# A change to a kernel

A Trainium2 kernel in raw Bass. Each change is traced through the code before it is run; then its result is given, and at the end why.

## The inputs

From the reference program:

~~~python
D_MODEL = 1024
BATCH = 1
SEQ = 256
DEPTH = 2
CHUNK = 64
Q_BLOCK = 128
HEAD_DIM = 64
N_HEADS_TOTAL = D_MODEL // HEAD_DIM
N_HEADS_B = N_HEADS_TOTAL // 4
N_HEADS_A = (N_HEADS_TOTAL - N_HEADS_B) // 2
N_HEADS_C = N_HEADS_TOTAL - N_HEADS_A - N_HEADS_B
DIFF_QK_DIM = HEAD_DIM // 2
DIFF_V_DIM = HEAD_DIM
WIDTH_A = N_HEADS_A * HEAD_DIM
WIDTH_B = N_HEADS_B * DIFF_V_DIM
WIDTH_C = N_HEADS_C * HEAD_DIM
B_QK_WIDTH = N_HEADS_B * 2 * DIFF_QK_DIM
D_MIX = WIDTH_A + WIDTH_B + WIDTH_C
IN_COLS = 3 * WIDTH_A + 2 * B_QK_WIDTH + WIDTH_B + 3 * WIDTH_C
LEFT_CHUNKS = 8
BAND = (LEFT_CHUNKS + 1) * CHUNK
REL_CLIP = 128
D_FF = 2816
NORM_EPS = 1e-6
NEG_INF = -1e30
FFN_RESIDUAL_WEIGHT = 0.5
MEM_LEN = 256
NSA_HEADS = 8
NSA_GROUPS = 2
NSA_HEAD_DIM = 64
CMP_BLOCK = 32
CMP_STRIDE = 16
CMP_HIDDEN = 4 * NSA_HEAD_DIM
SEL_BLOCK = 64
N_SEL = 16
WINDOW = 512
NSA_QBLOCK = 64
FORCE_SCORE = 1e4
GLA_HEADS = 4
GLA_HEAD_DK = 64
GLA_HEAD_DV = 128
GLA_RANK = 16
GLA_TAU = 16.0
def setup_inputs(seed=0):
    out = dict(first_inputs(seed))
    for name, value in second_inputs(seed + 1).items():
        if name != "x":
            out[name + "_2"] = value
    return out
def setup_inputs(seed=0):
    import zlib
    import numpy as np
    out = dict(_drawn_inputs(seed))
    spreads = {}
    factors = {'diff_lambda_q1': 3.687,
     'diff_lambda_k1': 8.0,
     'mem_2': 2.956,
     'ln_mix_2': 8.0,
     'b_merge_2': 8.0,
     'nsa_q_norm_2': 8.0,
     'nsa_k_norm_2': 8.0,
     'cmp_pe_2': 30.772,
     'gla_b_gate_2': 8.0,
     'gla_norm_2': 8.0,
     'mem_norm_2': 8.0,
     'mem_w_kv_2': 2.824,
     'mem_q_norm_2': 8.0,
     'mem_k_norm_2': 8.0,
     'ln_mlp_2': 5.934}
    for name, (base, spread) in spreads.items():
        noise = np.random.default_rng([zlib.crc32(name.encode()), seed]).standard_normal(out[name].shape)
        drawn = base * np.exp(spread * noise) if base else spread * noise
        out[name] = jnp.asarray(drawn.astype(out[name].dtype))
    for name, factor in factors.items():
        out[name] = (out[name] * factor).astype(out[name].dtype)
    return out
~~~

## The kernel

This version passes the check below. Parts that the changes do not touch are left out, as marked.

~~~python
import math
from collections import Counter
from contextlib import ExitStack
from dataclasses import dataclass
from typing import Any
import numpy as np
import concourse.bass as bass
from concourse import mybir
F32 = mybir.dt.float32
F32R = mybir.dt.float32r
I32 = mybir.dt.int32
ALU = mybir.AluOpType
ACT = mybir.ActivationFunctionType
AX = mybir.AxisListType
P = 128
S = 256
# ... lines 17 to 19 left out
L = 2
EPS = 1e-6
BIG = 1e30
HUGE = 3e38
# ... lines 24 to 31 left out
QKV_A, QKV_B, QKV_C = 768 + 1152, 0, 768
OUT_ORDER = (3, 4, 5, 6, 7, 0, 1, 2)
# ... lines 34 to 39 left out
LEVELS = (128, 64, 32, 16, 8, 4, 2, 1)
SCORE, TURNED, OUT = (4, 5), 6, 7
SEG = ((0, P), (P, S))
BLOCKS = (0, P, 2 * P)
HEAD_COL = {"stick": QKV_C, "band": QKV_A}
NSA_UNITS = 17
Y1_EVENT = {3: 1, 4: 1, 5: 2, 6: 3, 7: 4, 0: 5, 1: 6, 2: 7}
Y2_EVENT = {0: 1, 1: 2, 2: 3, 3: 4, 8: 5, 9: 6, 10: 7, 11: 8, 4: 9, 5: 9, 6: 10, 7: 10}
def mix1_order():
# ... lines 49 to 53 left out
    diff = [("qk", "diff")] + [("unit", "diff", t) for t in range(10)] + [("diff_norm", i) for i in range(3)]
    stick = [("qk", "stick")] + [("unit", "stick", t) for t in range(8)]
    band = [("qk", "band")] + [("unit", "band", t) for t in range(8)]
# ... lines 57 to 65 left out
    ready = lambda: sum(s in order for s in (("diff_norm", 2),)) + sum(
        ("unit", k, t) in order for k in ("stick", "band") for t in (3, 5, 7))
    for i, kt in enumerate(OUT_ORDER[:-4]):
# ... lines 69 to 81 left out
Y2_TILE = {2: 0, 1: 4, 0: 8}
BRANCHES = (2, 0, 1)
ROWS2 = {2: 0, 0: 0, 1: 4}
def mix2_work():
    windows, prep, mem, memory_in, gla, nsa = (
# ... lines 87 to 186 left out
def memory(nc, T, stack):
    def sb(name, shape, dtype=F32):
# ... lines 189 to 192 left out
    return Memory(
# ... lines 194 to 198 left out
        y_hi=sb("y_hi", [P, 12, S], F32R),
        y_lo=sb("y_lo", [P, 12, S], F32R),
        big=sb("big", [P, 12904]),
        memkv=sb("memkv", [P, MT, 1024]),
        soft=sb("soft", [P, 2, 2, 512]),
        qT=sb("qT", [P, 4, S]),
        kT=sb("kT", [P, 4, S]),
# ... lines 206 to 209 left out
        psum=stack.enter_context(nc.psum_tensor("psum", [P, 8, 512], F32)),
    )
class Views:
    def __init__(self, M):
        big, special, extra, consts, small = M.big, M.special, M.extra, M.consts, M.small
        at = [0]
# ... lines 216 to 224 left out
        self.causal = consts[:, 640:896]
# ... lines 226 to 247 left out
        self.z1 = tiles(big[:, 0:6144])
        self.post = [big[:, 6144 + 1024 * i:7168 + 1024 * i] for i in range(3)]
        self.band = big[:, 9216:10752].rearrange("p (h k) -> p h k", h=NA)
# ... lines 251 to 274 left out
        self.zz = tiles(big[:, 2048:2640])
# ... lines 276 to 318 left out
    def qk_jobs(self, kind, M):
# ... lines 320 to 322 left out
        if kind in HEAD_COL:
            col, scale = HEAD_COL[kind], -0.125 if kind == "band" else 0.125
# ... lines 325 to 340 left out
        slot, slot_hi = c % RING, c % RING_HI
# ... lines 342 to 415 left out
def in_mixer(c):
    block, at = divmod(c, PIECES1) if c < L * PIECES1 else divmod(c - L * PIECES1, PIECES2)
# ... lines 418 to 423 left out
        slot, slot_hi = c % RING, c % RING_HI
# ... lines 425 to 430 left out
def pe_program(M, V, sem):
    pe, psum, hi, lo = M.nc.tensor, M.psum, M.hi, M.lo
    h_hi, h_lo, y_hi, y_lo, soft, qT, kT = M.h_hi, M.h_lo, M.y_hi, M.y_lo, M.soft, M.qT, M.kT
    n = Counter()
    free = {0: None, 1: None, "turned": None, "out": None}
    def nxt(name, k=1):
        n[name] += k
        return n[name]
    def wait_free(bank):
        if free[bank]:
            pe.wait_ge(sem[free[bank][0]], free[bank][1])
# ... lines 442 to 445 left out
    def strip_piece(c, j, a_hi, a_lo, bank, feats=None):
        pe.wait_ge(sem["lo"], c + 1)
        slot, slot_hi = c % RING, c % RING_HI
# ... lines 449 to 458 left out
        slot, slot_hi = c % RING, c % RING_HI
# ... lines 460 to 464 left out
    def rows(c, kt, a_hi, a_lo, bank, start, stop=False):
# ... lines 466 to 477 left out
    def last_rows(c, kts, a_hi, a_lo, bank, turn, ylo={}):
# ... lines 479 to 485 left out
    def turned_tile(src, m, pairs, banks, ready, until):
        f = n["feats"]
        for pair in pairs:
            if ready == "x_in":
                pe.wait_ge(sem[f"x_in{m}"], 16)
            elif ready and pair % 2 == 0:
                pe.wait_ge(sem[ready], until + 2 * m + pair // 2 + 1)
            if m:
                pe.wait_ge(sem["xlo"], 8 * f + pair + 1)
# ... lines 495 to 511 left out
        slot, slot_hi = c % RING, c % RING_HI
# ... lines 513 to 539 left out
    def feed_forward(c, strips, gated, n0, turn_next):
# ... lines 541 to 547 left out
        def turn(s):
# ... lines 549 to 556 left out
            t.then_inc(sem["turned"], 1)
        def down(c, s):
            pe.wait_ge(sem["ylo"], s + 1)
            for i in range(kts):
                rows(c + i, (s - n0) % 2 * kts + i, y_hi, y_lo, 4, s == n0 and i == 0)
# ... lines 562 to 576 left out
        last_rows(c, order, y_hi, y_lo, 4, turn_next, {kts: n0 + strips} if gated else {})
        return c + 4
    def turn_qk(kind):
        for i, (src, col, count, _, _) in enumerate(V.qk_jobs(kind, M)):
            slot = i % 2
            wait_free(slot)
            for k in range(count):
                for m in range(MT):
                    t = pe.transpose(psum[:, SCORE[slot], k * S + m * P:k * S + m * P + P],
# ... lines 586 to 627 stand in the diff
            if u == 0:
                pe.wait_ge(sem["z1"], layer + 1)
                wait_free("out")
            for i in range(m + 1):
                t = pe.matmul(psum[:, OUT, (4 * m + h) * 64:(4 * m + h) * 64 + 64], soft[:, slot, 1, i * P:i * P + P],
# ... lines 633 to 647 stand in the diff
            wait_free("turned")
            pe.matmul(psum[:, TURNED, 0:384], V.tri, a, start=True, stop=False, skip_group_check=True)
# ... lines 650 to 663 stand in the diff
                i, j = step[1:]
                if i > 1 and j == 0:
                    pe.wait_ge(sem[f"z{i - 2}"], layer + 1)
                if i:
                    strip_piece(c0 + 4 * i + j, j, h_hi, h_lo, 2 * (i % 2))
            elif what == "qk":
                for i in {"diff": (0,), "stick": (1, 2, 3), "band": (3, 4, 5)}[step[1]]:
                    pe.wait_ge(sem[f"z{i}"], layer + 1)
                turn_qk(step[1])
                turned_qk[step[1]] = n["qk"]
# ... lines 674 to 699 stand in the diff
                pe.wait_ge(sem["ob"], layer + 1)
                wait_free("turned")
                for i in range(2):
# ... lines 703 to 706 left out
                free["turned"] = ("y1lo", nxt("y1lo"))
            elif what == "rows":
                i, kt = step[1:]
# ... lines 710 to 712 left out
                pe.wait_ge(sem["y1lo"], 7 * layer + Y1_EVENT[kt])
                rows(c0 + 24 + i, kt, y_hi, y_lo, 0, i == 0)
            elif what == "half":
                m, i = step[1:]
                kt = OUT_ORDER[-4:][i]
                pe.wait_ge(sem["y1lo"], 7 * layer + Y1_EVENT[kt])
                half_rows(c0 + 24 + KD - 4 + i, m, kt, y_hi, y_lo, 0, i == 3)
# ... lines 720 to 722 left out
    def mix2(layer, c0, turn_next):
# ... lines 724 to 726 left out
        ready_qk = {}
# ... lines 728 to 736 left out
        def mem_score(u):
            slot = u % 2
            pe.wait_ge(sem["qk"], ready_qk["mem"])
# ... lines 740 to 744 left out
            t.then_inc(sem["score"], 1)
            free[slot] = ("mn", nxt("mn", 2))
        def mem_out(u):
            slot = u % 2
            pe.wait_ge(sem["pt"], nxt("pt"))
# ... lines 750 to 757 left out
        def gla_score(hp, u):
            m, part = u // 2, u % 2
            toks = slice(m * P, m * P + P)
# ... lines 761 to 764 left out
            if u == 2:
                wait_free("turned")
                order = [(0, None)] + order + [(1, None)]
            for hh, i in order:
                half = slice(64 * hh, 64 * hh + 64)
                if i is None:
                    if hh:
                        pe.wait_ge(sem["rowtile"], nxt("rowtile"))
                    t = pe.matmul(psum[:, TURNED, hh * P:hh * P + P], V.decays[0][half, 0, 0:P], V.q_buf[half, 0, P:S],
                                  start=True, stop=True, skip_group_check=True)
                    if not hh:
                        t.then_inc(sem["rowtile"], 1)
# ... lines 777 to 782 left out
                t = pe.matmul(psum[:, SCORE[hh], i * P:i * P + P], lhsT, rhs, start=True, stop=True,
                              skip_group_check=True)
            t.then_inc(sem["score"], 1)
# ... lines 786 to 788 left out
        def gla_out(hp, m):
# ... lines 790 to 792 left out
            wait_free("turned")
            for hh in range(2):
# ... lines 795 to 797 left out
                if m:
                    t = pe.matmul(o, V.att_off[hh], V.gv[:, 0, h * P:h * P + P], start=False, stop=True,
                                  skip_group_check=True)
            t.then_inc(sem["go"], 1)
            free["turned"] = ("og", nxt("og"))
        def gla_step(i):
            if i == 0:
# ... lines 805 to 808 left out
                wait_free("turned")
# ... lines 810 to 821 left out
            elif i >= 6:
                pair = i - 6
# ... lines 824 to 827 left out
                for k in range(2):
                    for m in range(MT):
                        col = (2 * pair + k) * P
# ... lines 831 to 834 left out
        def nsa_step(i):
            h4 = V.hid[0].rearrange("p (k e n) -> p k e n", k=2, e=2)
            if i == 0:
                pe.wait_ge(sem["z_cmp"], layer + 1)
                wait_free("turned")
# ... lines 840 to 844 left out
            elif i == 2:
                pe.wait_ge(sem["cdve"], 8 * layer + 3)
                wait_free("turned")
# ... lines 848 to 851 left out
                free["turned"] = ("cdve", 8 * layer + 4)
            elif i == 4:
                pe.wait_ge(sem["cdve"], 8 * layer + 6)
                wait_free("turned")
                wait_free(0)
                pe.transpose(psum[:, TURNED, 64:96], V.kb, V.ident[0:32, 0:32])
                for e in range(2):
                    t = pe.matmul(psum[:, SCORE[0], 0:64], V.hid_rep[:, e, :], V.w2[:, 1, e, :], start=e == 0,
                                  stop=e == 1)
                t.then_inc(sem["cpe"], 1)
                free["turned"] = free[0] = ("cdve", 8 * layer + 7)
            elif i == 6:
                pe.wait_ge(sem["rotated"], layer + 1)
                turn_qk("nsa")
                ready_qk["nsa"] = n["qk"]
        def nsa_score(u):
            if u == 0:
                pe.wait_ge(sem["qk"], ready_qk["nsa"])
                pe.wait_ge(sem["cdve"], 8 * layer + 8)
                wait_free(0)
                for m in range(MT):
                    for j in range(4):
                        t = pe.matmul(psum[:, SCORE[0], m * P + 32 * j:m * P + 32 * j + 32],
                                      qT[:, j, m * P:m * P + P], V.kbd, start=True, stop=True, skip_group_check=True)
# ... lines 876 to 884 stand in the diff
                wait_free("turned")
                for m in range(MT):
                    t = pe.transpose(psum[:, TURNED, m * P:m * P + P], V.pc[:, m * P:m * P + P], V.ident)
# ... lines 888 to 907 stand in the diff
            if what == "strip":
                i, j = step[1:]
                name = names[i]
                if j == 0:
                    evicted(i)
                a_hi, a_lo = (y_hi, y_lo) if name in ("mk", "mv") else (h_hi, h_lo)
# ... lines 914 to 922 left out
            elif what == "cmp":
# ... lines 924 to 929 left out
                for jj in range(4):
                    k = 4 * j + jj
                    t = pe.matmul(psum[32 * jj:32 * jj + 32, OUT, kv * 256:kv * 256 + 256],
# ... lines 933 to 936 left out
            elif what == "take_cmp":
                free["out"] = ("z_cmp", layer + 1)
            elif what == "windows":
# ... lines 940 to 943 left out
                for g in range(2):
                    for m in range(MT):
                        col = ((m * 2 + kv) * 2 + g) * 128
                        t = pe.transpose(psum[:, SCORE[kv], g * S + m * P:g * S + m * P + P],
                                         V.doubled[:, col:col + 128], V.ident)
                t.then_inc(sem["wt"], 1)
                free[kv] = ("wsum", nxt("wsum"))
            elif what == "mem" and step[1] == 8:
# ... lines 952 to 954 left out
                ready_qk["mem"] = n["qk"]
            elif what == "mem" and step[1] == 4:
                pe.wait_ge(sem["mkey"], layer + 1)
                turn_qk("mem_k")
            elif what == "mem_unit":
                t = step[1]
# ... lines 961 to 967 stand in the diff
                gla_step(step[1])
            elif what == "decay" and step[2] == 3:
                n["eb"] += 2
# ... lines 971 to 975 left out
                    gla_score(hp, t)
            elif what == "nsa":
# ... lines 978 to 989 stand in the diff
                    evicted(len(names) + 1)
                    evicted(len(names))
                if b == 0 and i == 0:
                    pe.wait_ge(sem["branch"], 4 * layer + 2)
                if b == 1 and i == 0:
                    for bank in (0, 1, "turned", "out"):
                        wait_free(bank)
                kt = Y2_TILE[b] + i
                pe.wait_ge(sem["y2lo"], 10 * layer + Y2_EVENT[kt])
                rows(piece[step], kt, y_hi, y_lo, ROWS2[b], i == 0, i == 3)
            elif what == "last_branch":
                kt = Y2_TILE[1] + 2
                pe.wait_ge(sem["y2lo"], 10 * layer + Y2_EVENT[kt + 1])
                last_rows(last_c, (kt, kt + 1), y_hi, y_lo, ROWS2[1], None)
# ... lines 1004 to 1031 left out
def act_program(M, V, sem, landed):
    act, psum, T = M.nc.scalar, M.psum, M.T
    y_hi, soft = M.y_hi, M.soft
    n = Counter()
    pturn = {0: None, 1: None}
    def nxt(name, k=1):
        n[name] += k
        return n[name]
# ... lines 1040 to 1050 left out
        slot, slot_hi = c % RING, c % RING_HI
# ... lines 1052 to 1061 left out
    def feature_tile(gain, out_hi, banks, m):
        toks = slice(m * P, m * P + P)
        for pair, bank in enumerate(banks):
            act.wait_ge(sem["xt"], 8 * n["feats"] + 4 * m + pair + 1)
# ... lines 1066 to 1114 left out
    def feed_forward(c, strips, gated, n0, rstd, once=None):
# ... lines 1116 to 1131 left out
        def turn(c, s):
            bank = 4 if s == n0 else 2
            out = y_hi[:, (s - n0) % 2 * kts:(s - n0) % 2 * kts + kts, :]
            act.wait_ge(sem["turned"], s + 1)
# ... lines 1136 to 1163 left out
    def exponentials(slot, segments):
        prob = soft[:, slot, 0, :]
        mn, total = V.stat[slot][0:2]
        for i, (col, width) in enumerate(segments):
            w = slice(col, col + width)
            act.wait_ge(sem["mn"], nxt("mn"))
            t = act.activation(prob[:, w], prob[:, w], ACT.Exp, scale=-1.0, bias=mn[:, i:i + 1],
                               accum_out=total[:, i:i + 1])
        t.then_inc(sem["exp"], 1)
    def high_part(out, src, done, name, scale=1.0):
        act.wait_ge(sem[done[0]], done[1])
        act.activation(out, src, ACT.Copy, scale=scale).then_inc(sem[name], 1)
# ... lines 1176 to 1179 left out
    def mix1(layer, c0, rstd):
        def stick_logs(u):
            slot = u % 2
            a = soft[:, slot, 0, 0:384]
            act.wait_ge(sem["score"], n["score"])
            if pturn[slot]:
                act.wait_ge(sem["pturn"], pturn[slot])
            own(act.activation(a, psum[:, SCORE[slot], 0:384], ACT.Abs))
            own(act.activation(a, a, ACT.Exp, scale=-1.0))
            act.activation(a, a, ACT.Ln, bias=1.0).then_inc(sem["exp"], 1)
        for step in mix1_order():
# ... lines 1191 to 1196 left out
            elif what == "take" and step[1] % 2:
# ... lines 1198 to 1200 left out
                take(V.z1[:, :, i * 512:i * 512 + 512], 2, V.scale, f"z{i}")
            elif what == "qk":
                turn_qk(step[1])
            elif what == "unit":
                kind, t = step[1:]
                units = 8 if kind == "diff" else 6
                if t < units:
                    n["score"] += 1
                    if kind == "stick":
                        stick_logs(t)
# ... lines 1211 to 1226 stand in the diff
                    act.activation(w, w, ACT.Exp).then_inc(sem["w"], 1)
            elif what == "diff_norm" and step[1] == 0:
                rsqrt(V.ob_cells)
            elif what == "diff_norm" and step[1] == 2:
                high_part(flat(y_hi[:, 3:5, :]), psum[:, TURNED, :], ("obt", layer + 1), "y1hi")
            elif what == "rows":
                round_piece(c0 + 24 + step[1] + AHEAD)
            elif what == "half" and step[1:] == (0, 0):
                round_piece(c0 + 24 + KD - 4 + AHEAD)
            elif what == "half" and step[1:] == (0, 3):
                rest = last_rows(c0 + 24 + KD - 4, 4, 0, True)
        return c0 + 24 + KD, rest
    def mix2(layer, c0, rstd):
# ... lines 1240 to 1265 left out
        def gla_step(i):
# ... lines 1267 to 1283 left out
            elif i >= 6:
                pair = i - 6
                kts = slice(4 + 2 * pair, 6 + 2 * pair)
                high_part(flat(y_hi[:, kts, :]), psum[:, SCORE[pair], :], ("gt", nxt("gt")), "y2hi", V.gla_gain)
        for step in mix2_order():
# ... lines 1289 to 1326 left out
            elif what == "mem_unit":
# ... lines 1328 to 1330 left out
                if 0 <= t - 2 < 4:
                    high_part(y_hi[:, Y2_TILE[2] + t - 2, :], psum[:, OUT, 0:S], ("o", nxt("o")), "y2hi")
            elif what == "gla":
                gla_step(step[1])
            elif what == "decay":
                hp, i = step[1:]
                if i in (1, 2):
                    e = V.decays[i - 1]
                    act.wait_ge(sem["diff"], nxt("diff"))
                    own(act.activation(e, e, ACT.Abs))
                    act.activation(e, e, ACT.Exp, scale=-1.0 / 16).then_inc(sem["decay"], 1)
            elif what == "nsa":
# ... lines 1343 to 1352 left out
                elif i == 6:
                    turn_qk("nsa")
            elif what == "nsa_unit":
                t = step[1]
# ... lines 1357 to 1368 stand in the diff
                round_piece(piece[step] + AHEAD)
            elif what == "gate":
                b = step[1]
# ... lines 1372 to 1432 left out
def dve_program(M, V, sem):
    dve, psum, x = M.nc.vector, M.psum, M.x
    y_hi, y_lo, soft = M.y_hi, M.y_lo, M.soft
    n = Counter()
    prob_used = {0: None, 1: None}
    pt_used = {0: None, 1: None}
    def nxt(name, k=1):
        n[name] += k
        return n[name]
    def wait_used(table, slot):
        if table[slot]:
            dve.wait_ge(sem[table[slot][0]], table[slot][1])
# ... lines 1445 to 1455 left out
    def variance(cells, width):
        ss = cells[0]
        dve.tensor_scalar(ss, ss, 1.0 / width, EPS, ALU.mult, ALU.add).then_inc(sem["var"], 1)
# ... lines 1459 to 1461 left out
    def feature_tile(gain, out_hi, out_lo, banks, m):
        toks = slice(m * P, m * P + P)
        for pair, bank in enumerate(banks):
# ... lines 1465 to 1490 left out
    def row_add(bank, m):
# ... lines 1492 to 1495 left out
        for half in range(2):
            w = slice(512 * half, 512 * half + 512)
            dve.scalar_tensor_tensor(x[:, m, w], psum[:, bank + 2 * m + half, :], y, x[:, m, w], ALU.mult,
                                     ALU.add).then_inc(sem["x"], 1)
# ... lines 1500 to 1506 left out
    def add_plain(bank, m, done):
        dve.wait_ge(sem[done[0]], done[1])
        for half in range(2):
            w = slice(512 * half, 512 * half + 512)
            dve.tensor_tensor(x[:, m, w], x[:, m, w], psum[:, bank + 2 * m + half, :], ALU.add).then_inc(sem["x"], 1)
    def feed_forward(c, strips, gated, n0, rstd, gain, once=None):
# ... lines 1513 to 1515 left out
        col = width if gated else 0
        def product(s):
            bank = 2 if s == n0 + 1 else 0
            dve.wait_ge(sem["silu"], s + 1)
            if s:
                dve.wait_ge(sem["turned"], s)
            if s == n0:
                dve.wait_ge(sem["rstd"], rstd)
            for m in range(MT):
                t = dve.scalar_tensor_tensor(prod_s[:, m, :], psum[:, bank + m, col:col + width], V.scale[:, m:m + 1],
                                             act_s[:, m, :], ALU.mult, ALU.mult)
            t.then_inc(sem["prod"], 1)
        def low(s):
            bank = 4 if s == n0 else 2
            kt = slice((s - n0) % 2 * kts, (s - n0) % 2 * kts + kts)
            dve.wait_ge(sem["yhi"], s + 1)
            dve.tensor_tensor(flat(y_lo[:, kt, :]), flat(psum[:, bank:bank + kts // 2, :]), f32(flat(y_hi[:, kt, :])),
# ... lines 1533 to 1543 left out
            return c, add_norm(gain, 4)
        add_plain(4, 0, ("f", f))
        return c, lambda: add_plain(4, 1, ("used", c))
# ... lines 1547 to 1560 stand in the diff
        dve.wait_ge(sem["exp"], nxt("exp"))
        own(dve.reciprocal(inverse[:, 0:len(segments)], total[:, 0:len(segments)]))
        for i, (col, width) in enumerate(segments):
            w = slice(col, col + width)
            t = dve.tensor_scalar(prob[:, w], prob[:, w], inverse[:, i:i + 1], gates[i] if gates else None, ALU.mult,
                                  ALU.mult if gates else ALU.bypass)
        t.then_inc(sem["prob"], 1)
    def take_turned(slot, width):
        dve.wait_ge(sem["pturn"], nxt("pturn"))
        prob_used[slot] = ("pturn", n["pturn"])
        wait_used(pt_used, slot)
        dve.tensor_copy(soft[:, slot, 1, 0:width], psum[:, TURNED, 0:width]).then_inc(sem["pt"], 1)
# ... lines 1573 to 1576 left out
    def mix1(layer, c0, rstd):
# ... lines 1578 to 1580 left out
        def score(kind, u):
            if kind == "stick":
                n["score"] += 1
            elif kind == "diff":
# ... lines 1585 to 1593 stand in the diff
                normalise(slot, SEG, None)
            elif kind == "diff":
                h, m = u // 2, u % 2
                keys = (m + 1) * P
                prob = soft[:, slot, 0, :]
# ... lines 1599 to 1605 left out
                dve.scalar_tensor_tensor(prob[:, 0:keys], prob[:, S:S + keys], V.c_ratio[slot][:, 0:1],
                                         prob[:, 0:keys], ALU.mult, ALU.add).then_inc(sem["prob"], 1)
            else:
                zt, a = psum[:, SCORE[slot], 0:384], soft[:, slot, 0, 0:384]
                dve.wait_ge(sem["exp"], nxt("exp"))
                own(dve.scalar_tensor_tensor(V.lb[slot], zt, 0.0, a, ALU.min, ALU.subtract))
                dve.tensor_tensor(a, V.lb[slot], zt, ALU.subtract).then_inc(sem["lsub"], 1)
                dve.wait_ge(sem["lsub"], nxt("lsub"))
                for col in (0, S):
                    t = dve.tensor_tensor(a[:, col:col + P], a[:, col:col + P], V.strict, ALU.mult)
                t.then_inc(sem["prob"], 1)
        def turn(kind, u):
            slot = u % 2
            if kind != "stick":
                take_turned(slot, (u % 2 + 1) * P if kind == "diff" else 384)
# ... lines 1621 to 1623 left out
            wait_used(pt_used, slot)
            dve.tensor_tensor(soft[:, slot, 1, 0:384], V.lb[slot], psum[:, TURNED, 0:384],
                              ALU.add).then_inc(sem["logw"], 1)
        def late(u):
            w = soft[:, u % 2, 1, 0:384]
            dve.wait_ge(sem["w"], nxt("w"))
# ... lines 1630 to 1640 stand in the diff
                dve.tensor_tensor(o3, psum[:, OUT, :].rearrange("p (g d) -> p g d", d=64),
                                  V.r0.unsqueeze(2).broadcast_to((P, 8, 64)), ALU.mult).then_inc(sem["ob_read"], 1)
                dve.wait_ge(sem["ob_read"], layer + 1)
                own(dve.tensor_tensor(q3, o3, o3, ALU.mult))
                own(dve.tensor_reduce(V.ob_cells[0], q3, AX.X, ALU.add))
# ... lines 1646 to 1651 left out
            else:
                low_part(flat(y_lo[:, 3:5, :]), psum[:, TURNED, :], flat(y_hi[:, 3:5, :]), "y1hi", "y1lo")
        for step in mix1_order():
            what = step[0]
            if what == "take" and step[1] % 2 == 0:
# ... lines 1657 to 1659 left out
                take(V.z1[:, :, i * 512:i * 512 + 512], 0, V.scale, f"z{i}")
# ... lines 1661 to 1663 left out
                    own(dve.tensor_tensor(V.lams[:, 5:6], V.lams[:, 4:5], V.lam_c[:, 0:1], ALU.subtract))
            elif what == "unit":
                kind, t = step[1:]
# ... lines 1667 to 1676 stand in the diff
                    late(t - 1)
            elif what == "diff_norm":
                diff_norm(step[1])
        nxt("f")
        return c0 + 24 + KD, add_norm(V.post[1], 0)
    def rotate(q4, cos, sin, tmps):
# ... lines 1683 to 1688 left out
        return dve.tensor_tensor(x2, tmps[2], tmps[3], ALU.add)
    def mix2(layer, c0, rstd):
# ... lines 1691 to 1743 left out
        def mem_unit(t):
            if t < 4:
                slot, u = t % 2, t
                prob, mn = soft[:, slot, 0, :], V.stat[slot][0]
                dve.wait_ge(sem["score"], nxt("score"))
                wait_used(prob_used, slot)
                dve.wait_ge(sem["rstd"], done["mq"])
                for m in range(MT):
                    w = slice(m * S, m * S + S)
                    dve.tensor_scalar(prob[:, w], psum[:, SCORE[slot], w], V.cells8[2][:, 4 * m + u:4 * m + u + 1],
                                      HUGE, ALU.mult, ALU.min, accum_out=mn[:, m:m + 1]).then_inc(sem["mn"], 1)
            if 0 <= t - 1 < 4:
                take_turned((t - 1) % 2, 512)
            if 0 <= t - 2 < 4:
                u = t - 2
                pt_used[u % 2] = ("o", nxt("o"))
                kt = Y2_TILE[2] + u
# ... lines 1761 to 1763 left out
        def gla_step(i):
# ... lines 1765 to 1791 left out
            elif i >= 6:
                pair = i - 6
                kts = slice(4 + 2 * pair, 6 + 2 * pair)
                dve.wait_ge(sem["y2hi"], nxt("y2hi"))
                dve.scalar_tensor_tensor(flat(y_lo[:, kts, :]), psum[:, SCORE[pair], :], V.gla_gain,
                                         f32(flat(y_hi[:, kts, :])), ALU.mult, ALU.subtract).then_inc(sem["y2lo"], 1)
        def decay(hp, i):
            csum = V.gla_sum
            if i < 2:
                if i == 0:
                    dve.wait_ge(sem["o" if hp == 0 else "go"], n["o" if hp == 0 else "go"])
                for k in range(4):
                    half = LEVELS[4 * i + k]
# ... lines 1805 to 1808 left out
                t.then_inc(sem["diff"], 1)
# ... lines 1810 to 1817 left out
        def gla_unit(hp, t):
# ... lines 1819 to 1822 left out
            if t < 4:
# ... lines 1824 to 1826 left out
                dve.wait_ge(sem["score"], nxt("score"))
# ... lines 1828 to 1833 left out
                if part:
                    dve.tensor_reduce(V.att_flat.rearrange("p (h q) -> p h q", h=2), by_query, AX.X,
                                      ALU.add).then_inc(sem["att"], 1)
                else:
                    own(dve.tensor_reduce(prod[:, :, 4, :], by_query[:, :, :, 0:4], AX.X, ALU.add))
        def nsa_step(i):
# ... lines 1840 to 1873 left out
            elif i == 4:
# ... lines 1875 to 1881 left out
                dve.tensor_scalar(V.gates, V.zz[:, :, 256:280], -80.0, None, ALU.max).then_inc(sem["gclip"], 1)
# ... lines 1883 to 1886 left out
        def cmp_probs():
# ... lines 1888 to 1892 left out
            dve.wait_ge(sem["score"], nxt("score"))
            for m in range(MT):
                t = dve.tensor_tensor(g3(pc, m), g3(psum[:, SCORE[0], :], m), tab(V.cmp_table, m), ALU.add)
# ... lines 1896 to 1899 left out
        def cmp_finish():
# ... lines 1901 to 1909 left out
            own(dve.tensor_reduce(sum16, all3, AX.X, ALU.add))
            own(dve.tensor_scalar(sum16, sum16, 1e-30, None, ALU.max))
            own(dve.reciprocal(inv16, sum16))
            own(dve.tensor_tensor(by_m, by_m, V.gates[:, :, 0:8], ALU.mult))
            dve.tensor_tensor(all3, all3, inv16.unsqueeze(2).broadcast_to((P, 16, 16)),
                              ALU.mult).then_inc(sem["cprob"], 1)
# ... lines 1916 to 1936 stand in the diff
                j, b, g = (t - 1) // 4, (t - 1) // 2 % 2, (t - 1) % 2
                at = (1 + b) * 8 + 2 * j + g
                normalise(t % 2, SEG, [V.gates[:, m, at:at + 1] for m in range(MT)])
        def branch(b, m):
# ... lines 1941 to 1948 left out
            if b == 0:
                dve.tensor_tensor(V.merged[:, m, :], V.merged[:, m, :], g, ALU.add).then_inc(sem["branch"], 1)
                return
            for half in range(2):
                w = slice(512 * half, 512 * half + 512)
                dve.tensor_tensor(V.merged[:, m, w], V.merged[:, m, w], g[:, w], ALU.add).then_inc(sem["merged"], 1)
        for step in mix2_order():
# ... lines 1956 to 1962 left out
            elif what == "take":
                i = step[1]
                name = names[i]
                if name in ("nk", "mv", "z3", "gv"):
# ... lines 1967 to 1976 left out
                    cols = slice(0, 256 if name == "nk" else V.dests[name].shape[2])
                    take(V.dests[name][:, :, cols], 2 * (i % 2), V.m_cells[2] if name == "mv" else V.scale, "z_" + name)
                elif name == "merge":
                    cols = slice(512 * merges, 512 * merges + 512)
# ... lines 1981 to 1986 left out
            elif what == "take_cmp":
                dve.wait_ge(sem["hidden"], layer + 1)
                dve.tensor_copy(V.hid_rows, psum[:, OUT, :]).then_inc(sem["z_cmp"], 1)
# ... lines 1990 to 2045 left out
        elif s in (4, 5):
# ... lines 2047 to 2052 left out
    def tables(layer, s):
# ... lines 2054 to 2097 left out
def build(nc, T):
    with ExitStack() as stack:
        M = memory(nc, T, stack)
        V = Views(M)
        sem = {name: stack.enter_context(nc.semaphore("s_" + name)) for name in SEMAPHORES}
# ... lines 2103 to 2157 left out
def shape_constants():
    p, q = np.arange(P)[:, None], np.arange(P)[None, :]
    keys = np.arange(S)[None, :]
# ... lines 2161 to 2180 left out
    for i, half in enumerate(LEVELS[1:]):
# ... lines 2182 to 2188 left out
def kernel(**inputs):
# ... lines 2190 to 2194 left out
    band = a["rel_bias"][:, :, rel]
    at = np.arange(S)[None, :] - np.arange(P)[:, None] + 127
# ... lines 2197 to 2225 left out
~~~

## The check

Each version is built for the chip and then run in the instruction-level simulator with its race detector on. The run must end, and the outputs must be finite and agree with the reference within bounds. A version can fail by a data race, a semaphore race, a deadlock, NaN or inf, wrong values, a read of memory that it has not written, or a refusal by the build. The simulator fills memory that was never written with NaN and refuses most reads of bytes that still belong to an earlier tile. The race detector takes semaphore waits and drains, with what follows from them, as order. Queue order serves between TensorE's matmuls and transposes, except in the row-tile case below; on another engine it does not order a compute instruction's write after an earlier compute instruction's read, whatever the distance. It also counts as data races, when nothing orders them, two engines on one PSUM bank and 32-partition quadrant, reads included; two matmuls from different row tiles of one tiling mode into one bank and quadrant; and two Pool instructions in which different Q7 cores both read or both write the same 16 partitions, the cores being counted from each operand's start partition. A wait on an engine's compute instruction covers its earlier compute instructions. Most reads of SBUF or PSUM bytes last written under another tensor's name are refused, padding included.

## Change 1, to the kernel above

~~~diff
--- before.py
+++ after.py
@@ -586,42 +586,50 @@
                                      src[:, m, col + k * P:col + k * P + P], V.ident)
             t.then_inc(sem["qkt"], 1)
             free[slot] = ("qk", nxt("qk"))
-    def turn_blocks(slot, cols, last_value):
+    def turn_blocks(slot, cols):
         pe.wait_ge(sem["prob"], nxt("prob"))
         wait_free("turned")
         for i, col in enumerate(cols):
             t = pe.transpose(psum[:, TURNED, i * P:i * P + P], soft[:, slot, 0, col:col + P], V.ident)
         t.then_inc(sem["pturn"], 1)
-        free["turned"] = last_value
-    def causal_out(slot, base, v, col, start, stop):
-        probs = soft[:, slot, 1, :]
-        out = psum[base:base + 64, OUT, col:col + S]
-        pe.matmul(out[:, 0:P], v[:, 0, :], probs[:, 0:P], start=start, stop=stop, skip_group_check=True)
-        pe.matmul(out[:, P:S], v[:, 0, :], probs[:, P:2 * P], start=start, stop=False, skip_group_check=True)
-        t = pe.matmul(out[:, P:S], v[:, 1, :], probs[:, 2 * P:3 * P], start=False, stop=stop, skip_group_check=True)
-        t.then_inc(sem["o"], 1)
-    def causal_score(slot, q, k, ready):
+        free["turned"] = ("pt", nxt("taken"))
+    def causal_outs(first, v, col, start):
+        for i in range(2):
+            pe.wait_ge(sem["pt"], nxt("pt"))
+        for block, toks in ((0, slice(0, P)), (1, slice(P, S)), (2, slice(P, S))):
+            for g in range(2):
+                t = pe.matmul(psum[64 * g:64 * g + 64, OUT, col + toks.start:col + toks.stop], v[g][:, block // 2, :],
+                              soft[:, (first + g) % 2, 1, block * P:block * P + P], start=start and block < 2,
+                              stop=block != 1, skip_group_check=True)
+                if block == 2:
+                    t.then_inc(sem["o"], 1)
+    def pair_of_scores(first, blocks):
+        wait_free(first)
+        wait_free(1 - first)
+        for i, (cols, weights, moving) in enumerate(blocks):
+            for g in range(2):
+                half = slice(64 * g, 64 * g + 64)
+                t = pe.matmul(psum[:, SCORE[(first + g) % 2], cols], weights[half], moving[half], start=True, stop=True)
+                if i == len(blocks) - 1:
+                    t.then_inc(sem["score"], 1)
+    def causal_scores(first, q, k, ready):
         pe.wait_ge(sem["qk"], ready)
-        wait_free(slot)
-        bank = SCORE[slot]
-        pe.matmul(psum[:, bank, 0:P], q[:, 0:P], k[:, 0:P], start=True, stop=True)
-        pe.matmul(psum[:, bank, P:P + S], q[:, P:S], k, start=True, stop=True).then_inc(sem["score"], 1)
-        free[slot] = ("mn", nxt("mn", 2))
+        pair_of_scores(first, ((slice(0, P), q[:, 0:P], k[:, 0:P]), (slice(P, P + S), q[:, P:S], k)))
+        for g in range(2):
+            free[(first + g) % 2] = ("mn", nxt("mn", 2))
     def mix1(layer, c0, turn_next):
         turned_qk = {}
         def diff_score(u):
             h, m, slot = u // 2, u % 2, u % 2
             keys = (m + 1) * P
             pe.wait_ge(sem["qk"], turned_qk["diff"])
-            wait_free(slot)
+            wait_free(0)
             for j in range(2):
                 r = slice(32 * (2 * (h % 2) + j), 32 * (2 * (h % 2) + j) + 32)
-                if j:
-                    pe.wait_ge(sem["rowtile"], nxt("rowtile"))
-                t = pe.matmul(psum[:, SCORE[slot], j * S:j * S + keys], qT[r, h // 2, m * P:m * P + P],
+                t = pe.matmul(psum[:, SCORE[j], 0:keys], qT[r, h // 2, m * P:m * P + P],
                               kT[r, h // 2, 0:keys], start=True, stop=True)
-                t.then_inc(sem["score" if j else "rowtile"], 1)
-            free[slot] = ("mn", nxt("mn", 2))
+            t.then_inc(sem["score"], 1)
+            free[0] = free[1] = ("mn", nxt("mn", 2))
         def diff_out(u):
             h, m, slot = u // 2, u % 2, u % 2
             pe.wait_ge(sem["pt"], nxt("pt"))
@@ -633,15 +641,12 @@
                               V.z1[:, i, QKV_B + 512 + 64 * h:QKV_B + 576 + 64 * h], start=i == 0, stop=i == m,
                               skip_group_check=True)
             t.then_inc(sem["o"], 1)
-        def stick_score(u):
-            half, slot = slice(64 * (u % 2), 64 * (u % 2) + 64), u % 2
-            q, k = qT[half, u // 2, :], kT[half, u // 2, :]
+        def stick_scores(u):
+            q, k = qT[:, u // 2, :], kT[:, u // 2, :]
             pe.wait_ge(sem["qk"], turned_qk["stick"])
-            wait_free(slot)
-            bank = SCORE[slot]
-            pe.matmul(psum[:, bank, 0:S], k[:, 0:P], q, start=True, stop=True)
-            pe.matmul(psum[:, bank, S:384], k[:, P:S], q[:, P:S], start=True, stop=True).then_inc(sem["score"], 1)
-            free[slot] = ("lsub", nxt("lsub"))
+            pair_of_scores(0, ((slice(0, S), k[:, 0:P], q), (slice(S, 384), k[:, P:S], q[:, P:S])))
+            for slot in range(2):
+                free[slot] = ("lsub", nxt("lsub"))
         def stick_turn(u):
             a = soft[:, u % 2, 0, 0:384]
             pe.wait_ge(sem["prob"], nxt("prob"))
@@ -650,14 +655,12 @@
             pe.matmul(psum[:, TURNED, P:S], V.ones, a[:, S:384], start=False, stop=True,
                       skip_group_check=True).then_inc(sem["pturn"], 1)
             free["turned"] = ("logw", nxt("logw"))
-        def head_out(kind, u):
-            pe.wait_ge(sem["pt"], nxt("pt"))
-            if u % 2 == 0:
-                wait_free("out")
-            v = HEAD_COL[kind]
-            causal_out(u % 2, 64 * (u % 2), V.z1[:, :, v + 768 + 64 * u:v + 832 + 64 * u], S * (u // 2 % 2), True, True)
-            if u % 2:
-                free["out"] = ("y1lo", nxt("y1lo"))
+            nxt("taken")
+        def head_outs(kind, u):
+            wait_free("out")
+            at = HEAD_COL[kind] + 768 + 64 * u
+            causal_outs(0, [V.z1[:, :, at + 64 * g:at + 64 * g + 64] for g in range(2)], S * (u // 2 % 2), True)
+            free["out"] = ("y1lo", nxt("y1lo"))
         for step in mix1_order():
             what = step[0]
             if what == "strip":
@@ -674,26 +677,25 @@
             elif what == "unit":
                 kind, t = step[1:]
                 units = 8 if kind == "diff" else 6
-                if t < units:
-                    if kind == "diff":
+                if kind == "diff":
+                    if t < units:
                         diff_score(t)
-                    elif kind == "stick":
-                        stick_score(t)
+                elif t % 2:
+                    if t >= 3:
+                        head_outs(kind, t - 3)
+                elif t < units:
+                    if kind == "stick":
+                        stick_scores(t)
                     else:
-                        half = slice(64 * (t % 2), 64 * (t % 2) + 64)
-                        causal_score(t % 2, qT[half, t // 2, :], kT[half, t // 2, :], turned_qk[kind])
+                        causal_scores(0, qT[:, t // 2, :], kT[:, t // 2, :], turned_qk[kind])
                 if 0 <= t - 1 < units:
                     u = t - 1
                     if kind == "stick":
                         stick_turn(u)
                     else:
-                        turn_blocks(u % 2, [P * i for i in range(u % 2 + 1)] if kind == "diff" else BLOCKS,
-                                    ("pt", n["pt"] + 1 + (u > 0)))
-                if 0 <= t - 2 < units:
-                    if kind == "diff":
-                        diff_out(t - 2)
-                    else:
-                        head_out(kind, t - 2)
+                        turn_blocks(u % 2, [P * i for i in range(u % 2 + 1)] if kind == "diff" else BLOCKS)
+                if kind == "diff" and 0 <= t - 2 < units:
+                    diff_out(t - 2)
             elif what == "diff_norm" and step[1] == 0:
                 free["out"] = ("ob_read", layer + 1)
             elif what == "diff_norm" and step[1] == 2:
@@ -876,9 +878,8 @@
                 t.then_inc(sem["score"], 1)
                 free[0] = ("cmin", layer + 1)
                 return
-            j, b, g = (u - 1) // 4, (u - 1) // 2 % 2, (u - 1) % 2
-            half = slice(64 * g, 64 * g + 64)
-            causal_score(u % 2, qT[half, j, :], kT[half, b, :], ready_qk["nsa"])
+            j, b = (u - 1) // 4, (u - 1) // 2 % 2
+            causal_scores(1, qT[:, j, :], kT[:, b, :], ready_qk["nsa"])
         def nsa_turn(u):
             if u == 0:
                 pe.wait_ge(sem["cprob"], layer + 1)
@@ -888,20 +889,17 @@
                 t.then_inc(sem["cturn"], 1)
                 free["turned"] = ("cpt", layer + 1)
                 return
-            turn_blocks(u % 2, BLOCKS, ("pt", n["pt"] + 1 + (u > 1)))
-        def nsa_out(u):
-            if u == 0:
-                return
-            j, b, g = (u - 1) // 4, (u - 1) // 2 % 2, (u - 1) % 2
+            turn_blocks(u % 2, BLOCKS)
+        def nsa_outs(u):
+            j, b = (u - 1) // 4, (u - 1) // 2 % 2
             col = S * (j % 2)
             wait_free("out")
-            if b == 0 and g == 0:
+            if b == 0:
                 pe.wait_ge(sem["cpt"], layer + 1)
                 pe.matmul(psum[:, OUT, col:col + S], V.vb[:, j * P:j * P + P], V.pct, start=True, stop=False,
                           skip_group_check=True)
-            pe.wait_ge(sem["pt"], nxt("pt"))
-            causal_out(u % 2, 64 * g, V.zz[:, :, b * P + 64 * g:b * P + 64 * g + 64], col, False, True)
-            if b == 1 and g == 1:
+            causal_outs(1, [V.zz[:, :, b * P + 64 * g:b * P + 64 * g + 64] for g in range(2)], col, False)
+            if b:
                 free["out"] = ("y2lo", nxt("y2lo"))
         for step in mix2_order():
             what = step[0]
@@ -961,7 +959,7 @@
                 if t < 4:
                     mem_score(t)
                 if 0 <= t - 1 < 4:
-                    turn_blocks((t - 1) % 2, [0, S, P, S + P], ("pt", n["pt"] + 1 + (t > 1)))
+                    turn_blocks((t - 1) % 2, [0, S, P, S + P])
                 if 0 <= t - 2 < 4:
                     mem_out(t - 2)
             elif what == "gla":
@@ -978,12 +976,12 @@
                 nsa_step(step[1])
             elif what == "nsa_unit":
                 t = step[1]
-                if t < NSA_UNITS:
+                if t == 0 or t % 2 and t < NSA_UNITS:
                     nsa_score(t)
+                if t % 2 == 0 and t >= 4:
+                    nsa_outs(t - 3)
                 if 0 <= t - 1 < NSA_UNITS:
                     nsa_turn(t - 1)
-                if 0 <= t - 2 < NSA_UNITS:
-                    nsa_out(t - 2)
             elif what == "rows":
                 b, i = step[1:]
                 if b == 2 and i == 0:
@@ -1211,16 +1209,17 @@
                     elif kind == "diff":
                         keys = (t % 2 + 1) * P
                         exponentials(t % 2, ((0, keys), (S, keys)))
-                    else:
-                        exponentials(t % 2, SEG)
+                    elif t % 2 == 0:
+                        exponentials(0, SEG)
+                        exponentials(1, SEG)
                 if 0 <= t - 1 < units:
                     pturn[(t - 1) % 2] = nxt("pturn")
-                if 0 <= t - 2 < units:
-                    o, u = nxt("o"), t - 2
-                    if kind != "diff" and u % 2:
-                        kt = (0 if kind == "band" else 5) + u // 2
-                        col = S * (u // 2 % 2)
-                        high_part(y_hi[:, kt, :], psum[:, OUT, col:col + S], ("o", o), "y1hi")
+                if kind == "diff" and 0 <= t - 2 < units:
+                    nxt("o")
+                elif kind != "diff" and t % 2 and t >= 3:
+                    pair = (t - 3) // 2
+                    kt, col = (0 if kind == "band" else 5) + pair, S * (pair % 2)
+                    high_part(y_hi[:, kt, :], psum[:, OUT, col:col + S], ("o", nxt("o", 2)), "y1hi")
                 if kind == "stick" and 0 <= t - 1 < units:
                     w = soft[:, (t - 1) % 2, 1, 0:384]
                     act.wait_ge(sem["logw"], nxt("logw"))
@@ -1357,12 +1356,12 @@
                 if t == 0:
                     act.wait_ge(sem["cshift"], layer + 1)
                     act.activation(V.pc, V.pc, ACT.Exp, scale=-1.0).then_inc(sem["cexp"], 1)
-                elif t < NSA_UNITS:
-                    exponentials(t % 2, SEG)
-                u = t - 2
-                if 1 <= u < NSA_UNITS:
-                    o, j = nxt("o"), (u - 1) // 4
-                    if u % 4 == 0:
+                elif t % 2 and t < NSA_UNITS:
+                    exponentials(1, SEG)
+                    exponentials(0, SEG)
+                if t % 2 == 0 and t >= 4:
+                    o, j = nxt("o", 2), (t - 3) // 4
+                    if t % 4 == 2:
                         col = S * (j % 2)
                         high_part(y_hi[:, Y2_TILE[0] + j, :], psum[:, OUT, col:col + S], ("o", o), "y2hi")
             elif what == "rows":
@@ -1547,14 +1546,14 @@
     def low_part(out, src, high, name_hi, name_lo):
         dve.wait_ge(sem[name_hi], nxt(name_hi))
         dve.tensor_tensor(out, src, f32(high), ALU.subtract).then_inc(sem[name_lo], 1)
-    def minima(slot, tables, segments):
+    def minima(slot, tables, segments, scores=None):
         prob, mn = soft[:, slot, 0, :], V.stat[slot][0]
         dve.wait_ge(sem["score"], nxt("score"))
         wait_used(prob_used, slot)
         for i, ((col, width), table) in enumerate(zip(segments, tables)):
             w = slice(col, col + width)
-            dve.tensor_tensor_reduce(prob[:, w], psum[:, SCORE[slot], w], table, 1.0, HUGE, ALU.add, ALU.min,
-                                     mn[:, i:i + 1]).then_inc(sem["mn"], 1)
+            dve.tensor_tensor_reduce(prob[:, w], scores[i] if scores else psum[:, SCORE[slot], w], table, 1.0, HUGE,
+                                     ALU.add, ALU.min, mn[:, i:i + 1]).then_inc(sem["mn"], 1)
     def normalise(slot, segments, gates):
         prob = soft[:, slot, 0, :]
         total, inverse = V.stat[slot][1:3]
@@ -1585,9 +1584,10 @@
                 h, m = u // 2, u % 2
                 keys = (m + 1) * P
                 table = V.alibi[:, h, (1 - m) * P:(1 - m) * P + keys]
-                minima(u % 2, (table, table), ((0, keys), (S, keys)))
-            else:
-                minima(u % 2, (V.band[:, u, P:S], V.band[:, u, :]), SEG)
+                minima(u % 2, (table, table), ((0, keys), (S, keys)), [psum[:, bank, 0:keys] for bank in SCORE])
+            elif u % 2 == 0:
+                for i in range(2):
+                    minima(i, (V.band[:, u + i, P:S], V.band[:, u + i, :]), SEG)
         def finish(kind, u):
             slot = u % 2
             if kind == "band":
@@ -1630,11 +1630,11 @@
             for col in (0, S):
                 t = dve.tensor_tensor(w[:, col:col + P], w[:, col:col + P], V.strict, ALU.mult)
             t.then_inc(sem["pt"], 1)
-        def out(kind, u):
-            pt_used[u % 2] = ("o", nxt("o"))
-            if kind != "diff" and u % 2:
-                kt, col = (0 if kind == "band" else 5) + u // 2, S * (u // 2 % 2)
-                low_part(y_lo[:, kt, :], psum[:, OUT, col:col + S], y_hi[:, kt, :], "y1hi", "y1lo")
+        def outs(kind, u):
+            for slot in range(2):
+                pt_used[slot] = ("o", nxt("o"))
+            kt, col = (0 if kind == "band" else 5) + u // 2, S * (u // 2 % 2)
+            low_part(y_lo[:, kt, :], psum[:, OUT, col:col + S], y_hi[:, kt, :], "y1hi", "y1lo")
         def diff_norm(i):
             if i == 0:
                 dve.wait_ge(sem["o"], n["o"])
@@ -1667,10 +1667,12 @@
                 units = 8 if kind == "diff" else 6
                 if t < units:
                     score(kind, t)
+                if kind != "diff" and t % 2 and t >= 3:
+                    outs(kind, t - 3)
                 if 0 <= t - 1 < units:
                     turn(kind, t - 1)
-                if 0 <= t - 2 < units:
-                    out(kind, t - 2)
+                if kind == "diff" and 0 <= t - 2 < units:
+                    pt_used[t % 2] = ("o", nxt("o"))
                 if t < units:
                     finish(kind, t)
                 if kind == "stick" and 0 <= t - 1 < units:
@@ -1916,21 +1918,22 @@
         def nsa_unit(t):
             if t == 0:
                 cmp_probs()
-            elif t < NSA_UNITS:
-                minima(t % 2, (V.causal[:, P:S], V.causal), SEG)
+            elif t % 2 and t < NSA_UNITS:
+                minima(1, (V.causal[:, P:S], V.causal), SEG)
+                minima(0, (V.causal[:, P:S], V.causal), SEG)
+            if t % 2 == 0 and t >= 4:
+                for slot in (1, 0):
+                    pt_used[slot] = ("o", nxt("o"))
+                if t % 4 == 2:
+                    j = (t - 3) // 4
+                    col = S * (j % 2)
+                    kt = Y2_TILE[0] + j
+                    low_part(y_lo[:, kt, :], psum[:, OUT, col:col + S], y_hi[:, kt, :], "y2hi", "y2lo")
             if t == 1:
                 dve.wait_ge(sem["cturn"], layer + 1)
                 dve.tensor_copy(V.pct, psum[:, TURNED, 0:S]).then_inc(sem["cpt"], 1)
             elif 1 <= t - 1 < NSA_UNITS:
                 take_turned((t - 1) % 2, 384)
-            u = t - 2
-            if 1 <= u < NSA_UNITS:
-                pt_used[u % 2] = ("o", nxt("o"))
-                if u % 4 == 0:
-                    j = (u - 1) // 4
-                    col = S * (j % 2)
-                    kt = Y2_TILE[0] + j
-                    low_part(y_lo[:, kt, :], psum[:, OUT, col:col + S], y_hi[:, kt, :], "y2hi", "y2lo")
             if t == 0:
                 cmp_finish()
             elif t < NSA_UNITS:
~~~

### Trace

1. The diff, hunk by hunk.
 - `turn_blocks`: the TURNED release becomes `("pt", nxt("taken"))`.
 - `causal_outs`: two heads per call, two `pt` waits, two `o` increments, bank OUT partitions 0-63 and 64-127.
 - `pair_of_scores` and `causal_scores`: both SCORE banks filled together, two `score` increments, `mn` releases of +2 and +4.
 - `diff_score`: map j goes to bank `SCORE[j]`, the `rowtile` handshake goes, one `score` increment.
 - `stick_scores`: paired, `lsub` releases. `stick_turn` also counts `taken`. `head_outs` is paired.
 - Loops in PE mix1 and mix2: scores on one parity of t, outs on the other.
 - ACT: `exponentials` for both slots at once, `o` counted by 2.
 - DVE: `minima` takes `scores`, the band and NSA minima of a pair run together, and `outs` moves before `turn`.

2. Diff scores. For u=0 the row tiles are 0:32 and 32:64, writing banks 4 and 5. Removing the `rowtile` wait leaves two row tiles in different banks. Does the next unit, from other row tiles, reach a bank too early? `free[0] = free[1] = ("mn", nxt("mn", 2))`, and `wait_free(0)` precedes both matmuls. DVE's second minimum reads bank 5 and makes the second `mn` increment, so both banks are released. The single `score` increment sits on j=1 and covers the earlier matmul. `scores[i]` has width `keys`, equal to the segment width.

3. `rowtile` count. The PE program both increments it and waits on it, and the wait and increment of each diff unit went together. The pair left in `gla_score` stays balanced.

4. Paired score matmuls. With first=0, g=0 uses rows 0:64 and bank 4, and g=1 uses rows 64:128 and bank 5. With first=1 (NSA), g=0 goes to bank 5 and g=1 to bank 4. For u=1 the old g was 0 on slot 1, and for u=2 it was 1 on slot 0, so the mapping agrees. Each bank gets one row tile per pair, and both `wait_free` calls come before the first matmul. The Trainium skill's TensorE page says matmuls complete in program order, so the two `score` increments arrive in order.

5. `taken` against `pt`. Each `take_turned` and each stick `late` increments `pt` once. PE counts `taken` once per `turn_blocks` and once per `stick_turn`. At diff u=0 the old value was 0+1=1 and the new one is 1. At u=1 the old one was 0+1+1=2 and the new one is 2. NSA u=0 returns before `turn_blocks` and releases on `cpt`, with no `pt`. The counts match in the printed lines.

6. Stick. PE t=0 issues scores 0 and 1. At t=1 it runs `stick_turn(0)`. At t=2 it issues scores 2 and 3 after `lsub` of units 0 and 1, then `stick_turn(1)`. At t=3 it runs `head_outs(0)`, then `stick_turn(2)`. DVE and ACT handle one unit per t: `stick_logs(t)` writes `soft[:, slot, 0]` only after `pturn[slot]`, which for t=2 was set at t=1 to unit 0's count and for t=3 at t=2 to unit 1's. `head_outs(0)` needs `pt` of unit 1, which DVE makes at t=2 from a `pturn` that PE made at t=2. No cycle arises. DVE `outs(0)` at t=3 sets `pt_used` before `turn(2)` writes `soft[:, 0, 1]`, so that write is covered.

7. OUT bank. In `causal_outs`, g=0 and g=1 write disjoint quadrants, and all contract 128 rows, so there is one row tile. Block 1's start clears bits over the bank, but block 0 is already complete and is not added to. Block 2 finds the bits of P:S set and adds. The next pair waits on `y1lo` through `wait_free("out")`. ACT reads after the second `o`, and DVE after `y1hi`.

8. Band, first pair. At DVE t=0, `score("band", 0)` runs `minima(0, ...)` and `minima(1, ...)`, writing `soft[:, 0, 0]` and `soft[:, 1, 0]`. `normalise(0)` follows at t=0 and `normalise(1)` at t=1. ACT makes both `exp` increments at t=0, so the waits resolve in order. At t=1 `turn(band, 0)` calls `take_turned(0, 384)`, which sets `prob_used[0]` to unit 0's `pturn`.

9. Band, second pair. DVE at t=2 runs in this order: `score(kind, t)`, then `turn(kind, t - 1)`, then `finish`. So `score("band", 2)` issues `minima(0)` for unit 2 and `minima(1)` for unit 3. Is slot 1's probability half free then? It holds unit 1's normalised probabilities from t=1. `wait_used(prob_used, 1)` reads the table entry, and unit 1's entry is set only in `take_turned(1, ...)`, called from `turn("band", 1)`, later in this same t=2. The entry met is from before band unit 1, so its wait does not cover unit 1's transposes.

10. Does another wait close it? PE at t=2 issues `causal_scores(0, ...)` for units 2 and 3 first, then `turn_blocks(1, BLOCKS)`, which reads `soft[:, 1, 0, col:col + P]` three times. The `score` wait in `minima(1)` is met by a matmul that stands before those transposes, so it orders nothing about them. `minima` has no wait beyond `score` and `prob_used`. PE's `prob` wait orders the transposes after `normalise(1)` only. The DVE write of unit 3's scores and the PE read of unit 1's probabilities are therefore unordered. If DVE runs first, unit 1 is transposed from the wrong data as well.

11. The same in NSA. At t=3, `minima(0)` for unit 4 writes `soft[:, 0, 0]`, while unit 2 is turned later, at t=3, by `take_turned(0, 384)`. `prob_used[0]` is older than unit 2. The same gap follows for every later pair.

12. Is there a deadlock before that? PE's t=2 scores wait for the `mn` of pair 0, already made at DVE t=0. `turn_blocks(1)` waits for `prob` of unit 1 from DVE t=1 and `pt` of unit 0, also from DVE t=1. Nothing waits in a circle. New operands are plain slices of passing shapes, with no new build rule in play.

13. Weighing. Diff and stick hold. From the band's second pair on, slot 1's probabilities are overwritten with no wait on their transposes. The missing order holds on every schedule, and wrong values would be only its consequence. The forecast is a data race on `soft`, between the DVE minima and the PE transposes.

Verdict before the run: it fails with a data race (chance of passing: 4 in 100).

### Result

The version failed with a data race.

~~~text
RaceCondition: Single-core race (core 0)
WRITE(soft) without proper synchronization with prior op READ(soft) which is PE instruction #1330, but this WRITE is only synchronized with PE instructions through #1329.
Prior Instruction I-4725 :  PE Matmult wait:S[s_pt]>=15 out=[dt.float32@psum_set+3072:[[4096, 128], [1, 128]]] in=[dt.float32@consts_set:[[1024, 128], [1, 128]], dt.float32@soft_set+1024:[[2048, 128], [1, 128]]] start_tensor_calc=True stop_tensor_calc=True is_transpose=True tile_size=(128, 128) tile_position=(0, 0) 
Current Instruction I-17950 : DVE TENSOR_TENSOR_REDUCE_ADD_MIN wait:S[s_pturn]>=14 out=[dt.float32@soft_set+1024:[[2048, 128], [1, 128]], dt.float32@small_set+47:[[512, 128], [1, 1]]] in=[dt.float32@psum_set+2560:[[4096, 128], [1, 128]], dt.float32@big_set+10112:[[12904, 128], [1, 128]], 300000000000000000000000000000000000000, 1] isa_opcode=174 verify=True op_name=TENSOR_TENSOR_REDUCE_ADD_MIN rd1_en=True subdim=0 shape=CustomDveShape.TTSS imm2=0.0 row=2 perf_max=0 stateful=False 
~~~

## Trying a fix

Steps 9 and 10 found it: the write at `soft_set+1024`, with `big_set+10112`, is band unit 3's minimum; its `s_pturn>=14` ends at stick, while PE #1330 transposes unit 1. The late minimum must follow `take_turned`. Step 11 names the NSA twin, mended alike.

~~~diff
--- before.py
+++ after.py
@@ -1587,6 +1587,5 @@
                 minima(u % 2, (table, table), ((0, keys), (S, keys)), [psum[:, bank, 0:keys] for bank in SCORE])
             elif u % 2 == 0:
-                for i in range(2):
-                    minima(i, (V.band[:, u + i, P:S], V.band[:, u + i, :]), SEG)
+                minima(0, (V.band[:, u, P:S], V.band[:, u, :]), SEG)
         def finish(kind, u):
             slot = u % 2
@@ -1672,4 +1671,6 @@
                 if 0 <= t - 1 < units:
                     turn(kind, t - 1)
+                if kind == "band" and t % 2 == 0 and t < units:
+                    minima(1, (V.band[:, t + 1, P:S], V.band[:, t + 1, :]), SEG)
                 if kind == "diff" and 0 <= t - 2 < units:
                     pt_used[t % 2] = ("o", nxt("o"))
@@ -1921,5 +1922,4 @@
             elif t % 2 and t < NSA_UNITS:
                 minima(1, (V.causal[:, P:S], V.causal), SEG)
-                minima(0, (V.causal[:, P:S], V.causal), SEG)
             if t % 2 == 0 and t >= 4:
                 for slot in (1, 0):
@@ -1935,4 +1935,6 @@
             elif 1 <= t - 1 < NSA_UNITS:
                 take_turned((t - 1) % 2, 384)
+            if t % 2 and t < NSA_UNITS:
+                minima(0, (V.causal[:, P:S], V.causal), SEG)
             if t == 0:
                 cmp_finish()
~~~

`take_turned` waits for the preceding unit's `pturn` and records it before the second minimum overwrites that slot. The orders of `score`, `mn` and `exp` stay the same. The new DVE wait needs only probabilities and `pt` counts made one step earlier, and PE needs no new minimum before those transposes, so no cycle appears. The paired NSA code has not been reached yet, so a second fault there remains the main risk. Chance of passing: 87 in 100.

The patched version passed the check.

The run confirms that both moves together pass; the patched version was not run on a chip. The patch cures the fault. It gives up running the pair's second minimum ahead of the previous unit's copy; at NSA t=1 the new order is unneeded. The NSA hunk was not tested alone. The forecast's "needs only probabilities and `pt` counts" is false: `causal_scores`, which stands before those transposes in PE's queue, also waits for the previous pair's `mn`. DVE makes those counts two steps earlier, so there is still no cycle. That stick set the slot-1 entry rests on left-out lines.

## Why change 1 failed

The rule comes from the message and the code: a write needs a wait reaching the earlier reader when that reader is on another engine. Before the change each minimum served unit t, and unit t−2 of its slot had been turned at t−1, so the entry was current. The Trainium skill's architecture page calls unsynchronised concurrent access by independent engines a real hazard, so a chip can transpose overwritten probabilities.

The trace in hindsight. Steps 9 and 10 decided it and hold: slot 1's old `prob_used` entry, and scores issued ahead of the transposes. Step 9's "from before band unit 1" agrees with the printed wait of 14 against band unit 1's 16 (8 diff + 6 stick + 2). Step 11's second place, NSA unit 4 over unit 2 in slot 0, follows from the code, but no run showed it failing. The patched version keeps the diff bank split, the paired scores and the `taken` counts, so the conclusions of steps 2 to 7 on them stand in the simulator.

To carry over. When units are batched in pairs over two slots, check for the second unit's slot that the table entry its wait reads has already been updated for the last reader of that slot, or that another wait covers that reader. A wait for the new scores does not cover a reader that is issued after them.
